# A change to a kernel

A Trainium2 kernel in raw Bass. Each change is traced through the code before it is run; then its result is given, and at the end why.

## The inputs

From the reference program:

~~~python
D_MODEL = 1024
BATCH = 1
SEQ = 512
DEPTH = 1
DEC_BATCH = 8
DEC_SEQ = 8
PAST_LEN = 4096
PAGE_SIZE = 128
POOL_WIDTH = D_MODEL
POOL_WINDOWS = (2, 4, 8, 16)
POOL_GROUPS = len(POOL_WINDOWS)
POOL_GROUP_DIM = POOL_WIDTH // POOL_GROUPS
POOL_BUF = max(POOL_WINDOWS) - 1
LRU_WIDTH = D_MODEL
LRU_HEADS = 8
LRU_HEAD_DIM = LRU_WIDTH // LRU_HEADS
CONV_WIDTH = 4
LRU_C = 8.0
N_BRANCH = 2
IN_WIDTH = POOL_WIDTH + 2 * LRU_WIDTH + N_BRANCH * D_MODEL
PEER_HEADS = 8
PEER_NKEYS = 128
PEER_EXPERTS = PEER_NKEYS * PEER_NKEYS
PEER_TOPK = 16
PEER_DKEY = 256
PEER_DHALF = PEER_DKEY // 2
PEER_BLOCK = 256
NORM_EPS = 1e-6
F32 = jnp.float32
kernel_name = "hybrid_pool_rglru_peer_adaln_step"
~~~

The reference program's inputs, by name, type and shape:

~~~text
x_prompt: float32 [1, 512, 1024]
x_sample: float32 [8, 8, 1024]
c_prompt: float32 [1, 1024]
c_sample: float32 [8, 1024]
state_pool: float32 [1, 8, 15, 1024]
state_conv: float32 [1, 8, 3, 1024]
state_lru: float32 [1, 8, 1024]
norm1: float32 [1, 1024]
norm2: float32 [1, 1024]
w_ada: float32 [1, 1024, 6144]
b_ada: float32 [1, 6144]
w_in: float32 [1, 1024, 5120]
b_gate: float32 [1, 2048]
pool_mix: float32 [1, 4, 256, 256]
pool_scale: float32 [1, 1024]
conv_w: float32 [1, 4, 1024]
conv_b: float32 [1, 1024]
w_rg: float32 [1, 8, 128, 128]
b_rg: float32 [1, 1024]
w_ig: float32 [1, 8, 128, 128]
b_ig: float32 [1, 1024]
lru_lambda: float32 [1, 1024]
w_branch_a: float32 [1, 1024, 1024]
w_branch_b: float32 [1, 1024, 1024]
w_out: float32 [1, 1024, 1024]
w_q: float32 [1, 1024, 2048]
sub_keys: float32 [1, 8, 2, 128, 128]
expert_u: float32 [1, 16384, 1024]
expert_v: float32 [1, 16384, 1024]
final_norm: float32 [1024]
~~~

## The kernel

This version passes the check below. Parts that the changes do not touch are left out, as marked.

~~~python
from contextlib import ExitStack
import concourse.bass as bass
from concourse import mybir
P = 128
D = 1024
KT = D // P
SEQ, SB, ST = 512, 8, 8
NS = SB * ST
NR = SB + 1
WINDOWS = (2, 4, 8, 16)
PB = max(WINDOWS) - 1
CW = 4
CB = CW - 1
HEADS, NKEYS, TOPK = 8, 128, 16
SLOTS = HEADS * TOPK
EPS = 1e-6
LOWEST = -3.0e38
GROUP_P = (128, 384)
GROUP_S = (NS, 0)
N_MAX = max(GROUP_P)
TILES = 5
TILE_STEPS = (4, 8, 8, 8, 8)
STEP0 = (0, 4, 12, 20, 28)
# ... lines 24 to 31 stand in the diff
ALU, ACT, AX = mybir.AluOpType, mybir.ActivationFunctionType, mybir.AxisListType
# ... lines 33 to 39 stand in the diff
        return [(("ss1", "ss2")[b], g, 0)]
    if kind in GROUPED:
        name, count = GROUPED[kind]
        return [(name, g, b * count + i) for i in range(count)]
    return [unit] if kind in PER else []
def group_tiles(g):
    return (0, 1) if g == 0 else (2, 3, 4)
def mixer_units(g):
    units = [("square", g, 0), ("norm", g, 0)] + [("xb", g, c) for c in range(8)] + [("yb", g, 0), ("yb", g, 1)]
    units += [("rgig", g, q) for q in range(4)]
    for q in range(4):
        units += [("yb", g, c) for c in range(2 + 2 * q, 4 + 2 * q) if c < 8] + [("lru", g, q)]
    units += [("u", g, c) for c in range(8)] + [("mg", g, c) for c in range(8)]
    units += [("mix", g, q) for q in range(4)] + [("mg", g, c) for c in range(8, 16)]
# ... lines 54 to 64 stand in the diff
        place = max(place, first + int(before * (last - first) / total))
        if sum(len(products_of(u)) for u in places[place] + [unit]) > NBANK:
            place += 1
        places[place].append(unit)
        before += max(weight_of(unit), 0.01)
def deal(units, places, first, last):
    for n, unit in enumerate(units):
        places[first + n * (last - first) // len(units)].append(unit)
def staggered(places, between):
    s, before = [], []
    for n, units in enumerate(places):
        assert sum(len(products_of(u)) for u in units) <= NBANK
        s += between(n, 0) + [("read",) + u for u in before] + [("make",) + u for u in units] + between(n, 1)
        before = units
# ... lines 79 to 92 stand in the diff
    def pair_entries(steps):
        def between(n, after):
            t, i = steps[n // PAIRS]
            out = [(("pair", "sum")[after], "pair", t, (i, n % PAIRS))]
            if after and n % PAIRS == PAIRS - 1 and i == TILE_STEPS[t] - 1:
                out += [("both", "final", t, 0)]
            return out
        return between
# ... lines 101 to 113 stand in the diff
PRODUCTS = [p for role, *unit in SCHEDULE if role in ("make", "both") for p in products_of(tuple(unit))]
NUMBER = {p: n for n, p in enumerate(PRODUCTS)}
def nth(product):
    kind, g, i = product
    return g * PER[kind] + i + 1
def weight_blocks():
    blocks = {}
    for role, *unit in SCHEDULE:
        kind, g, b = unit
        if role == "make" and (kind in COLS or kind in ("ada", "rgig", "mix", "keytop")):
            if kind in COLS:
                b = b // 2
            if kind in ("rgig", "mix"):
                b = 0
            blocks[kind, g, b] = products_of(tuple(unit))[-1]
    return list(blocks.items())
BLOCKS = weight_blocks()
BLOCK_NO = {unit: n for n, (unit, _) in enumerate(BLOCKS)}
def trunk(nc, A):
    ctx = ExitStack()
    with ctx:
# ... lines 135 to 140 left out
        NB = KT * N_MAX
        arena = sb("arena", [P, 6 * NB + CEXT + UEXT])
        at, place = 0, {}
        for name, size in (("x", NB), ("h", NB), ("xc", NB), ("gy", NB), ("conv", CEXT), ("i", NB), ("pool", UEXT),
                           ("gb", NB)):
            place[name] = at
            at += size
        def region(name, size):
            return arena[:, place[name]:place[name] + size]
# ... lines 150 to 165 left out
        iota16 = sb("iota16", [P, 16])
# ... lines 167 to 182 left out
        idx0 = sb("idx0", [P, 2, SLOTS], U32)
        gsm0 = sb("gsm0", [P, 2, SLOTS])
        step_idx = sb("step_idx", [P, 2, 2, TOPK], U32)
        dots = sb("dots", [P, TOPK])
# ... lines 187 to 190 left out
        v_sum = ctx.enter_context(nc.psum_tensor("v_sum", [P, D], F32))
        state = tok0[:, 0:2, :].rearrange("p a d -> p (a d)")
        state_pool = state[:, 0:KT * SB * PB].rearrange("p (k b t) -> p k b t", k=KT, b=SB)
        s1 = KT * SB * PB
        state_conv = state[:, s1:s1 + KT * SB * CB].rearrange("p (k b t) -> p k b t", k=KT, b=SB)
        s2 = s1 + KT * SB * CB
        state_lru = state[:, s2:s2 + KT * SB].rearrange("p (k b) -> p k b", k=KT)
# ... lines 198 to 212 stand in the diff
            return tok0[:, t, :] if t < 2 else region("conv", NB)[:, (t - 2) * D:(t - 1) * D]
        def x1_rows(t):
            return tok0[:, 2 + t, :] if t < 2 else region("i", NB)[:, (t - 2) * D:(t - 1) * D]
        const_in, c_in, bias_in, norm_in, x_in, state_in = (sem(x) for x in (
            "const_in", "c_in", "bias_in", "norm_in", "x_in", "state_in"))
        weight_in = [sem(f"weight_in{i}") for i in range(NW)]
        ready = {k: sem(f"{k}_ready") for k in PER}
        taken = {k: sem(f"{k}_taken") for k in PER}
        silu_done, zeros_done, square_done, std_done, h_scaled, h_prompt, h_sample = (sem(x) for x in (
            "silu_done", "zeros_done", "square_done", "std_done", "h_scaled", "h_prompt", "h_sample"))
        ms_done, conv_done, sqrt_done, scan_done, gy_done, pooled_done, exp_done, centered = (
            sem(x) for x in ("ms_done", "conv_done", "sqrt_done", "scan_done", "gy_done",
                             "pooled_done", "exp_done", "centered"))
        dve_step, coef_done, idx_done, rates_done = (sem(x) for x in ("dve_step", "coef_done", "idx_done", "rates_done"))
        u_in = [sem(f"u_in{i}") for i in range(NU)]
        v_in = [sem(f"v_in{i}") for i in range(NV)]
        u_free, v_free, idx_copied, dots_done, gelu_done, wts_done, scaled_done, paired_done = (sem(x) for x in (
# ... lines 230 to 233 left out
        def sizes(g):
            return GROUP_S[g], GROUP_P[g], GROUP_S[g] + GROUP_P[g]
        def conv_ext(g):
            s, p, n = sizes(g)
            w = (s // ST) * (ST + CB) + p + CB
            rows = region("conv", KT * w).rearrange("p (k w) -> p k w", k=KT)
            smp = rows[:, :, 0:w - p - CB].rearrange("p k (b t) -> p k b t", t=ST + CB) if s else None
            return smp, rows[:, :, w - p - CB:w]
        def pool_ext(g):
            s, p, n = sizes(g)
            w = (s // ST) * (ST + PB) + p + PB
            rows = region("pool", KT * w).rearrange("p (k w) -> p k w", k=KT)
            smp = rows[:, :, 0:w - p - PB].rearrange("p k (b t) -> p k b t", t=ST + PB) if s else None
            return rows, smp, rows[:, :, w - p - PB:w]
        def queries(g):
            n = sizes(g)[2] + GROUP_S[g]
# ... lines 250 to 255 stand in the diff
            sp.dma_start(c_t[:, :, :], A["c_t"]).then_inc(c_in, 16)
            sp.dma_start(b_ada, A["b_ada"][:, 0:5 * D].broadcast_to([NR, 5 * D])).then_inc(bias_in, 16)
            sp.dma_start(g2_rows[:, :], A["b_ada"][:, 5 * D:].broadcast_to([NR, D])).then_inc(bias_in, 16)
            def load_weights(n):
                unit, _ = BLOCKS[n]
                kind, g, b = unit
                if n >= NW:
                    last = BLOCKS[n - NW][1]
                    sp.wait_ge(ready[last[0]], nth(last))
                slot = weights[:, n % NW, :]
                if kind == "rgig":
                    dst = slot.rearrange("p (a h n) -> p a h n", a=2, h=HEADS)
                    sp.dma_start(dst[:, 0], A["w_rg"]).then_inc(weight_in[n % NW], 16)
# ... lines 269 to 276 stand in the diff
                else:
                    name = {"ada": "w_ada", "bb": "w_branch_b", "ba": "w_branch_a", "out": "w_out", "q": "w_q"}.get(kind, "w_in")
                    c = (COLS.get(kind, 0) + b) * WB
                    src = A[name][:, :, c:c + WB]
                    dst = slot.rearrange("p (k n) -> p k n", k=KT)
                sp.dma_start(dst, src).then_inc(weight_in[n % NW], 16)
            for n in range(len(BLOCKS)):
                load_weights(n)
                if n == 2:
                    sp.dma_start(cols("x", 0), A["x_t0"]).then_inc(x_in, 16)
                    sp.dma_start(state_pool, A["state_pool_t"]).then_inc(state_in, 16)
                    sp.dma_start(state_conv, A["state_conv_t"]).then_inc(state_in, 16)
                    sp.dma_start(state_lru, A["state_lru_t"]).then_inc(state_in, 16)
                if BLOCKS[n][0] == ("xb", 1, 0):
                    sp.wait_ge(ready["tok"], nth(("tok", 1, 3)))
                    sp.dma_start(cols("x", 1), A["x_t1"]).then_inc(x_in, 16)
            sp.wait_ge(tails, 2 * 4)
            sp.dma_start(A["conv_p"], conv_tail[:, :, :]).then_inc(out_done, 16)
            sp.dma_start(A["pool_p"], pool_tail[:, :, :]).then_inc(out_done, 16)
            sp.dma_start(A["lru_p"], lru_tail[:, :]).then_inc(out_done, 16)
# ... lines 297 to 301 left out
        def _(pool):
# ... lines 303 to 305 left out
            def take_indices(t, i, table, par):
                nc.gpsimd.tensor_copy(step_idx[:, table, par, :], idx_of(t)[:, bass.ds(i * TOPK, TOPK)]).then_inc(idx_copied, 1)
            def fetch(table, par, k):
                rows, slots, free, landed, source = ((u_rows, NU, u_free, u_in, A["expert_u"]),
                                                     (v_rows, NV, v_free, v_in, A["expert_v"]))[table]
                pool.wait_ge(free, 1)
                pool.sem_inc(free, -1)
# ... lines 313 to 316 left out
            def fetch_step(u_step, v_step, odd, number):
# ... lines 318 to 320 left out
                pool.wait_ge(idx_copied, number * 2 + (3 if u_step else 2))
                for k in range(0, TOPK, 2):
                    if u_step:
                        fetch(0, 1 - odd, k)
                        fetch(0, 1 - odd, k + 1)
                    fetch(1, odd, k)
                    fetch(1, odd, k + 1)
            def following(t, i):
# ... lines 329 to 349 stand in the diff
                            fetch_step((t, i + 1), (t, i), (STEP0[t] + first + j) % 2, two * 2 + (STEP0[t] + first + j))
                    if (end - first) % 2:
                        fetch_step((t, end), (t, end - 1), (STEP0[t] + end - 1) % 2, STEP0[t] + end - 1)
        @block.tensor
        def _(pe):
            done = [0]
            def begin(product):
                n = NUMBER[product]
                assert n == done[0]
                done[0] += 1
                if n >= NBANK:
                    old = PRODUCTS[n - NBANK]
                    pe.wait_ge(taken[old[0]], nth(old))
                return banks[n % NBANK]
            def block_of(unit):
                n = BLOCK_NO[unit]
                seen = sum(16 * (1 + (u[0] == "rgig")) for m, (u, _) in enumerate(BLOCKS[:n + 1]) if m % NW == n % NW)
                pe.wait_ge(weight_in[n % NW], seen)
                return weights[:, n % NW, :]
            def finish(ins, product):
                ins.then_inc(ready[product[0]], 1)
            def ada(i):
# ... lines 372 to 375 left out
                for k in range(KT):
                    ins = nc.tensor.matmul(bank[0:NR, 0:WB], silu_c[:, k, :], w[:, k, :], start=k == 0, stop=k == KT - 1)
# ... lines 378 to 415 left out
            def lru_gates(g, q):
# ... lines 417 to 419 left out
                for c in (2 * q, 2 * q + 1):
                    pe.wait_ge(conv_done, g * KT + c + 1)
                    for a in range(2):
                        product = ("rgig", g, 2 * c + a)
                        bank = begin(product)
                        finish(nc.tensor.matmul(bank[:, 0:n], w[:, a, c, :], xc[:, c, :], start=True, stop=True), product)
            def mix(g, q):
# ... lines 427 to 430 left out
                for j in range(2):
                    product = ("mix", g, 2 * q + j)
                    bank = begin(product)
                    for k in range(2):
                        ins = nc.tensor.matmul(bank[:, 0:n], w[:, q, k, j * P:(j + 1) * P], pooled[:, 2 * q + k, :], start=k == 0, stop=k == 1)
# ... lines 436 to 438 left out
            def token_rows(t):
                g = int(t >= 2)
                for i in range(4):
                    product = ("tok", t, i)
                    src = cols(("h", "x")[i // 2], g)
# ... lines 444 to 448 left out
                    for j in range(4):
                        k = 4 * (i % 2) + j
                        if t:
                            lo = first_col(t, NS)
                            tile = src[:, k, lo:lo + P]
                        else:
# ... lines 455 to 472 stand in the diff
                m = rows_of(t)
                if first:
                    pe.wait_ge(norm_in, 16)
                    if t:
                        pe.wait_ge(v_read, t)
                for j in range(2):
                    ins = nc.tensor.matmul(v_sum[0:m, j * 512:(j + 1) * 512], zeros[:, 0:m], final_norm[0:1, 0:512], start=first, stop=not first)
                if not first:
                    ins.then_inc(v_tile, 1)
            def sum_pairs(t, number, pairs):
                m = rows_of(t)
                add = ident2[:, :] if t == 0 else ident[:, :]
                for j in pairs:
                    pe.wait_ge(paired_done, number * PAIRS + (j + 1))
                    row = v_rows[:, (2 * j + 1) % NV, :]
                    for half in (slice(0, 512), slice(512, D)):
                        nc.tensor.matmul(v_sum[0:m, half], add, row[:, half], start=False, stop=False).then_inc(v_free, 1)
            for role, kind, g, b in SCHEDULE:
                if kind == "loop":
                    first, end = b
# ... lines 493 to 501 left out
                        finish(nc.tensor.matmul(bank[:, 0:512], select[:, int(g > 0), :], g2_rows[:, i * 512:(i + 1) * 512], start=True, stop=True), ("g2", g, i))
# ... lines 503 to 525 left out
        def _(act):
            for dst, name in ((vecs, "vecs"), (ident, "ident"), (ident2, "ident2"), (select, "select"), (inv_count, "inv_count"), (iota16, "iota16")):
                act.dma_start(dst[:], A[name]).then_inc(const_in, 16)
            act.wait_ge(c_in, 16)
            nc.scalar.activation(silu_c[:, :, :], c_t[:, :, :], ACT.Silu).then_inc(silu_done, 1)
            act.wait_ge(centered, 1)
            nc.scalar.activation(sp_tmp[:, 1, :], sp_tmp[:, 0, :], ACT.Exp).then_inc(exp_done, 1)
            def take(product):
                act.wait_ge(ready[product[0]], nth(product))
                return banks[NUMBER[product] % NBANK]
            def square(g, b):
# ... lines 537 to 544 stand in the diff
                    nc.scalar.activation(sq[:, k, :], x[:, k, :], ACT.Square).then_inc(square_done, 1)
            def norm(g, which):
                s, p, n = sizes(g)
                h = cols("h", g)
                act.wait_ge(ms_done, 2 * g + which + 1)
                nc.scalar.activation(rstd[:, 0:n], ms[:, 0:n], ACT.Sqrt).then_inc(std_done, 1)
                act.wait_ge(coef_done, 3)
                act.wait_ge(h_scaled, 2 * g + which + 1)
                for k in range(KT):
                    nc.scalar.activation(h[:, k, s:n], h[:, k, s:n], ACT.Identity, scale=coef[:, which, k, SB:NR],
                                         bias=mod_t[:, 24 * which + k, SB:NR]).then_inc(h_prompt, 1)
            def columns(kind, g, c):
                s, p, n = sizes(g)
                if kind not in ("bb", "ba", "out"):
                    bank = take((kind, g, c))
# ... lines 560 to 566 stand in the diff
                    elif kind == "u":
                        rows, smp, prm = pool_ext(g)
                        if s:
                            nc.scalar.activation(smp[:, c, :, PB:], bank[:, 0:NS].rearrange("p (b t) -> p b t", b=SB), ACT.Copy)
                        nc.scalar.activation(prm[:, c, PB:], bank[:, s:n], ACT.Copy).then_inc(taken[kind], 1)
                    elif kind == "yb":
                        nc.scalar.activation(cols("gy", g)[:, c, :], bank[:, 0:n], ACT.Gelu_apprx_tanh).then_inc(taken[kind], 1)
                    elif kind == "mg":
# ... lines 575 to 578 left out
                        dst = cols(("conv", "gb")[c // 8], g)[:, c % 8, :]
                        nc.scalar.activation(dst, bank[:, 0:n], ACT.Sigmoid, bias=vec(("b_gate_a", "b_gate_b")[c // 8])[:, c % 8:c % 8 + 1]).then_inc(taken[kind], 1)
                    elif kind == "q":
# ... lines 582 to 584 left out
                        at = NS if s else 0
                        nc.scalar.activation(q[:, c, at:], bank[:, 0:n], ACT.Copy).then_inc(taken[kind], 1)
# ... lines 587 to 602 left out
            def mix(g, q):
                n = sizes(g)[2]
                z = cols("pool", g)
                for c in (2 * q, 2 * q + 1):
# ... lines 607 to 609 left out
                    nc.scalar.activation(z[:, c, :], bank[:, 0:n], ACT.Copy, scale=vec("pool_scale")[:, c:c + 1]).then_inc(taken["mix"], 1)
            def token_rows(t):
                for i in range(4):
# ... lines 613 to 615 left out
                        act.wait_ge(pooled_done, 4)
                        act.wait_ge(out_done, 16 * 3)
                    if i == 0 and t == 2:
                        act.wait_ge(taken["ba"], nth(("ba", 1, 7)))
# ... lines 620 to 629 stand in the diff
                act.wait_ge(wts_done, number + 1)
            def scale_pair(number, j):
                k = 2 * j + 1
                row = v_rows[:, k % NV, :]
                act.wait_ge(v_in[k % NV], number * (16 * TOPK // NV) + 16 * (k // NV + 1))
                nc.scalar.activation(row, row, ACT.Copy, scale=wts[:, k:k + 1]).then_inc(scaled_done, 1)
            def final(t):
# ... lines 637 to 644 left out
            for role, kind, g, b in SCHEDULE:
                if kind == "loop":
                    first, end = b
# ... lines 648 to 690 left out
        def _(dve):
# ... lines 692 to 694 left out
            def link(ins):
                steps[0] += 1
                ins.then_inc(dve_step, 1)
                dve.wait_ge(dve_step, steps[0])
# ... lines 699 to 701 left out
            def take(product):
                dve.wait_ge(ready[product[0]], nth(product))
                return banks[NUMBER[product] % NBANK]
# ... lines 705 to 719 left out
            def begin():
                dve.wait_ge(const_in, 16 * N_CONST)
                lam = vec("lru_lambda")
                link(V.tensor_scalar(sp_tmp[:, 0, :], lam, -1.0, None, ALU.mult))
                V.tensor_tensor(sp_tmp[:, 0, :], sp_tmp[:, 0, :], lam, ALU.min).then_inc(centered, 1)
                V.memset(dots[:, :], 0.0).then_inc(u_free, NU)
                V.memset(gelus[:, :], 0.0).then_inc(v_free, NV)
                dve.wait_ge(bias_in, 32)
                softplus()
            def ada(i):
                bank = take(("ada", 0, i))
                if i < 20:
                    dst = mod_rows[:, i * WB:(i + 1) * WB]
                    bias = b_ada[:, i * WB:(i + 1) * WB]
                else:
                    dst = bias = g2_rows[:, (i - 20) * WB:(i - 19) * WB]
                V.tensor_tensor(dst, bank[0:NR, 0:WB], bias, ALU.add).then_inc(taken["ada"], 1)
            def coefficients():
                dve.wait_ge(taken["modT"], 1)
                for which in range(2):
# ... lines 740 to 742 left out
                    ins = V.tensor_tensor(coef[:, which, :, :], coef[:, which, :, :], norm_w, ALU.mult)
# ... lines 744 to 746 left out
            def norm(g, which):
# ... lines 748 to 751 left out
                V.tensor_scalar(ms[:, 0:n], bank[:, 0:n], 1.0 / D, EPS, ALU.mult, ALU.add).then_inc(taken[("ss1", "ss2")[which]], 1)
                dve.wait_ge(taken[("ss1", "ss2")[which]], g + 1)
                dve.sem_inc(ms_done, 1)
                dve.wait_ge(std_done, m + 1)
# ... lines 756 to 761 stand in the diff
                    link(V.tensor_tensor(hs, hs, over_time(coef[:, which, :, 0:SB]), ALU.mult))
                    link(V.tensor_tensor(hs, hs, over_time(mod_t[:, 24 * which:24 * which + 8, 0:SB]), ALU.add))
                    if which:
                        twice = h[:, :, 0:NS].rearrange("p k (o n) -> p k o n", o=1).broadcast_to([P, KT, 2, NS])
                        link(V.tensor_copy(h_twice.rearrange("p k (o n) -> p k o n", o=2), twice))
                    dve.sem_inc(h_sample, 1)
                else:
                    dve.sem_inc(h_sample, 1)
                if which == 0:
                    smp, prm = conv_ext(g)
                    rows, psmp, pprm = pool_ext(g)
                    if g:
                        link(V.tensor_copy(pprm[:, :, 0:PB], pool_tail[:, :, :]))
                    else:
                        dve.wait_ge(state_in, 48)
                        dve.wait_ge(ready["modT"], 1)
# ... lines 778 to 781 left out
            def conv(g, c):
# ... lines 783 to 838 left out
            def pooling(g, q):
# ... lines 840 to 858 left out
                if s:
# ... lines 860 to 864 left out
                    inv = inv_count[:, q:q + 1, :].broadcast_to([P, 2, 16])
# ... lines 866 to 870 left out
                if q == 3:
                    dve.sem_inc(tails, 2)
            def gated(kind, g, c):
                s, p, n = sizes(g)
                ga, gb, x = cols("conv", g), cols("gb", g), cols("x", g)
                if kind == "ba" and c == 0:
                    dve.wait_ge(taken["mg"], nth(("mg", g, 15)))
                bank = take((kind, g, c))
                if kind == "ba":
                    V.tensor_tensor(ga[:, c, :], ga[:, c, :], bank[:, 0:n], ALU.mult).then_inc(taken[kind], 1)
                elif kind == "bb":
                    link(V.tensor_tensor(gb[:, c, :], gb[:, c, :], bank[:, 0:n], ALU.mult))
                    dve.wait_ge(taken["ba"], nth(("ba", g, c)))
                    V.tensor_tensor(gb[:, c, :], gb[:, c, :], ga[:, c, :], ALU.add).then_inc(taken[kind], 1)
                else:
                    if s:
                        gate = over_time(mod_t[:, 16 + c:17 + c, 0:SB])
                        tmp = small[:, 0:NS].rearrange("p (o b t) -> p o b t", o=1, b=SB)
                        link(V.tensor_tensor(tmp, bank[:, 0:NS].rearrange("p (o b t) -> p o b t", o=1, b=SB), gate, ALU.mult))
# ... lines 890 to 976 stand in the diff
                dve.wait_ge(u_in[k % NU], number * (16 * TOPK // NU) + 16 * (k // NU + 1))
                ins = V.tensor_tensor_reduce(out=row, in0=row, in1=h2_rows(t), scale=1.0, scalar=0.0, op0=ALU.mult, op1=ALU.add,
                                             accum_out=dots[:, k:k + 1])
                ins.then_inc(u_free if k < TOPK - 1 else dots_done, 1)
                if k == TOPK - 1:
                    dve.wait_ge(dots_done, number + 1)
                    dve.sem_inc(u_free, 1)
            def weigh(t, i, number):
                if t or i:
                    dve.wait_ge(paired_done, number * PAIRS)
                dve.wait_ge(gelu_done, number + 1)
# ... lines 988 to 999 left out
            def final(t):
# ... lines 1001 to 1003 left out
                for i in range(2):
                    bank = take(("g2", t, i))
                    half = slice(i * 512, (i + 1) * 512)
                    mark(V.tensor_tensor(y[:, half], y[:, half], bank[0:m, :], ALU.mult), taken["g2"], nth(("g2", t, i)))
# ... lines 1008 to 1010 left out
                dve.sem_inc(ymean, 1)
# ... lines 1012 to 1015 left out
                V.scalar_tensor_tensor(out=y, in0=y, scalar=fin[0:m, 3:4], in1=final_norm[0:m, :], op0=ALU.mult, op1=ALU.mult).then_inc(yready, 1)
            begin()
            for role, kind, g, b in SCHEDULE:
                if kind == "loop":
                    first, end = b
# ... lines 1021 to 1023 left out
                elif role == "pair":
                    i, j = b
                    next_tile = g if i + 1 < TILE_STEPS[g] else g + 1 if g + 1 < TILES else None
                    pair(g, i, STEP0[g] + i, j, next_tile)
# ... lines 1028 to 1034 stand in the diff
                elif kind == "modT":
                    coefficients()
                elif kind == "norm":
                    norm(g, b)
# ... lines 1039 to 1057 left out
def kernel(x_prompt, x_sample, c_prompt, c_sample, state_pool, state_conv, state_lru, norm1, norm2, w_ada, b_ada,
# ... lines 1059 to 1066 left out
    def rows(a):
# ... lines 1068 to 1096 left out
    A, launched = {}, {}
# ... lines 1098 to 1100 left out
        A[name] = nc.dram_tensor("in_" + name, a.shape, mybir.dt.from_np(a.dtype), kind="ExternalInput").ap()
    for name, shape in OUTPUTS.items():
        A[name] = nc.dram_tensor("out_" + name, shape, F32, kind="ExternalOutput").ap()
    for name in ("w_ada", "w_in", "w_branch_a", "w_branch_b", "w_out", "w_q"):
        A[name] = A[name].rearrange("(k p) n -> p k n", p=P)
# ... lines 1106 to 1115 left out
~~~

## The check

Each version is built for the chip and then run in the instruction-level simulator with its race detector on. The run must end, and the outputs must be finite and agree with the reference within bounds. A version can fail by a data race, a semaphore race, a deadlock, NaN or inf, wrong values, a read of memory that it has not written, or a refusal by the build. The simulator fills memory that was never written with NaN and refuses most reads of bytes that still belong to an earlier tile. The race detector takes semaphore waits and drains, with what follows from them, as order. Queue order serves between TensorE's matmuls and transposes, except in the row-tile case below; on another engine it does not order a compute instruction's write after an earlier compute instruction's read, whatever the distance. It also counts as data races, when nothing orders them, two engines on one PSUM bank and 32-partition quadrant, reads included; two matmuls from different row tiles of one tiling mode into one bank and quadrant; and two Pool instructions in which different Q7 cores both read or both write the same 16 partitions, the cores being counted from each operand's start partition. A wait on an engine's compute instruction covers its earlier compute instructions. Most reads of SBUF or PSUM bytes last written under another tensor's name are refused, padding included.

## Change 1, to the kernel above

~~~diff
--- before.py
+++ after.py
@@ -24,8 +24,8 @@
 WB = 256
 NW, NU, NV, NBANK = 3, 4, 8, 6
 PAIRS = TOPK // 2
-PEELED = 5
-CHOICE_PLACES, DENSE_PLACES, TOK_PLACES = 26, 80, 84
+PEELED = {2: 7, 3: 5, 4: 0}
+CHOICE_PLACES, DENSE_PLACES, TOK_PLACES = 10, 80, 83
 VEC = ("norm1", "norm2", "pool_scale", "conv_b", "b_rg", "b_ig", "lru_lambda",
        "conv_w0", "conv_w1", "conv_w2", "conv_w3", "b_gate_a", "b_gate_b")
 F32, U32 = mybir.dt.float32, mybir.dt.uint32
@@ -33,7 +33,7 @@
 PER = {"ada": 24, "modT": 1, "ss1": 1, "xb": 8, "rgig": 16, "yb": 8, "u": 8, "mix": 8, "mg": 16, "bb": 8,
        "ba": 8, "out": 8, "ss2": 1, "q": 16, "tok": 4, "score": 4, "g2": 2}
 COLS = {"xb": 4, "u": 0, "yb": 8, "mg": 12, "bb": 0, "ba": 0, "out": 0, "q": 0}
-GROUPED = {"rgig": ("rgig", 4), "mix": ("mix", 2), "tok": ("tok", 4), "keytop": ("score", 2), "final": ("g2", 2)}
+GROUPED = {"rgig": ("rgig", 4), "mix": ("mix", 2), "tok": ("tok", 4), "keytop": ("score", 1), "final": ("g2", 2)}
 def products_of(unit):
     kind, g, b = unit
     if kind == "norm":
@@ -54,11 +54,13 @@
     units += [(k, g, c) for k in ("ba", "bb") for c in range(8)]
     for c in range(8):
         units += [("out", g, c), ("square", g, 1 + c)]
-    return units + [("norm", g, 1)] + [("q", g, c) for c in range(16)]
-def choice_units(t, z):
-    return [("keytop", t, z), ("pairtop", t, z), ("number", t, z)]
+    return units + [("norm", g, 1)]
+def query_units(g):
+    return [("q", g, c) for c in range(16)]
+def choice_units(t, y):
+    return [("keytop", t, y), ("pairtop", t, y), ("number", t, y)]
 def weight_of(unit):
-    return {"ada": 0.5, "tok": 0.5, "keytop": 0.5, "rgig": 0.8, "mix": 0.8}.get(unit[0], float(len(products_of(unit))))
+    return {"ada": 0.5, "tok": 0.5, "keytop": 0.3, "rgig": 0.8, "mix": 0.8}.get(unit[0], float(len(products_of(unit))))
 def spread(units, places, first, last):
     total, before, place = sum(max(weight_of(u), 0.01) for u in units), 0.0, first
     for unit in units:
@@ -79,14 +81,19 @@
     return s + [("read",) + u for u in before]
 def schedule():
     start = [[("ada", 0, i)] for i in range(20)] + [[("modT", 0, 0)]] + [[u] for u in mixer_units(0)]
-    start += [[("tok", t, 0)] for t in group_tiles(0)] + [[u] for u in choice_units(0, 0)]
-    s = staggered(start, lambda n, after: []) + [("both", "dots", 0, 0)]
+    start += [[("tok", t, 0)] for t in group_tiles(0)] + [[u] for u in query_units(0)[:5]]
+    for queries, chosen in zip((query_units(0)[5:9], query_units(0)[9:13], query_units(0)[13:]), choice_units(0, 0)):
+        start += [[u] for u in queries] + [[chosen]]
+    s = staggered(start, lambda n, after: [])
+    second = [[u] for u in choice_units(0, 1)] + [[]]
+    s += staggered(second, lambda n, after: [] if after else [("dots", "dots", 0, n)])
     steps = [(t, i) for t in group_tiles(0) for i in range(TILE_STEPS[t])]
     places = [[] for _ in range(PAIRS * len(steps))]
-    deal(choice_units(0, 1) + choice_units(1, 0) + choice_units(1, 1), places, 0, CHOICE_PLACES)
+    later = [u for t, y in ((0, 2), (0, 3), (1, 0), (1, 1), (1, 2), (1, 3)) for u in choice_units(t, y)]
+    deal(later, places, 0, CHOICE_PLACES)
     for i in range(4):
-        places[2 * i + 1].append(("ada", 0, 20 + i))
-    spread(mixer_units(1), places, CHOICE_PLACES, DENSE_PLACES)
+        places[i].append(("ada", 0, 20 + i))
+    spread(mixer_units(1) + query_units(1), places, CHOICE_PLACES, DENSE_PLACES)
     deal([("tok", t, 0) for t in group_tiles(1)], places, DENSE_PLACES, TOK_PLACES)
     deal(choice_units(2, 0), places, TOK_PLACES, PAIRS * (len(steps) - 1))
     deal(choice_units(2, 1), places, PAIRS * (len(steps) - 1), len(places))
@@ -101,13 +108,14 @@
     s += staggered(places, pair_entries(steps))
     for t in group_tiles(1):
         last = TILE_STEPS[t] - 1
-        if t + 1 < TILES:
-            steps = [(t, i) for i in range(PEELED)]
-            places = [[] for _ in range(PAIRS * PEELED)]
-            deal(choice_units(t + 1, 0) + choice_units(t + 1, 1), places, 0, len(places))
-            s += staggered(places, pair_entries(steps)) + [("both", "loop", t, (PEELED, last))]
-        else:
-            s += [("both", "loop", t, (0, last))]
+        if PEELED[t]:
+            steps = [(t, i) for i in range(PEELED[t])]
+            places = [[] for _ in range(PAIRS * PEELED[t])]
+            chosen = [(2, 2), (2, 3)] if t == 2 else []
+            deal([u for n, y in chosen + [(t + 1, y) for y in range(4)] for u in choice_units(n, y)], places, 0, len(places))
+            s += staggered(places, pair_entries(steps))
+        if PEELED[t] < last:
+            s += [("both", "loop", t, (PEELED[t], last))]
         s += staggered([[] for _ in range(PAIRS)], pair_entries([(t, last)]))
     return s
 SCHEDULE = schedule()
@@ -198,15 +206,14 @@
         pool_s = tok0[:, 2, 0:KT * SB * PB].rearrange("p (k b t) -> p k b t", k=KT, b=SB)
         ms, rstd = (region("gb", 2 * N_MAX)[:, i * N_MAX:(i + 1) * N_MAX] for i in range(2))
         h_twice = region("gb", 2 * N_MAX + KT * P)[:, 2 * N_MAX:].rearrange("p (k n) -> p k n", k=KT)
-        choice = region("pool", 12 * SLOTS).rearrange("p (a s) -> p a s", s=SLOTS)
-        top_i = choice[:, 0:2, :].bitcast(U32).rearrange("p a (h k) -> p (a h) k", k=TOPK)
-        best_j = choice[:, 2, :].bitcast(U32).rearrange("p (h k) -> p h k", k=TOPK)
-        part_u = choice[:, 3:5, :].bitcast(U32)
-        exps = choice[:, 5, :]
+        kept = region("pool", 12 * SLOTS).rearrange("p (a s) -> p a s", s=SLOTS)
+        rows_g0 = region("i", 6 * SLOTS).rearrange("p (a s) -> p a s", s=SLOTS)
         def idx_of(t):
-            return idx0[:, t, :] if t < 2 else choice[:, 4 + t, :].bitcast(U32)
+            return idx0[:, t, :] if t < 2 else kept[:, 4 + t, :].bitcast(U32)
         def gsm_of(t):
-            return gsm0[:, t, :] if t < 2 else choice[:, 7 + t, :]
+            return gsm0[:, t, :] if t < 2 else kept[:, 7 + t, :]
+        def exps_of(t):
+            return (rows_g0 if t < 2 else kept)[:, 5, :]
         def vec(name):
             return vecs[:, VEC.index(name), :]
         def h2_rows(t):
@@ -250,6 +257,8 @@
             return arena[:, place["xc"]:place["xc"] + 2 * KT * n].rearrange("p (k n) -> p k n", k=2 * KT)
         def by_seq(view):
             return view[:, :, 0:NS].rearrange("p k (b t) -> p k b t", b=SB)
+        def quarter(n):
+            return range(n * TOPK // 4, (n + 1) * TOPK // 4)
         block = ctx.enter_context(nc.Block())
         @block.sync
         def _(sp):
@@ -269,8 +278,8 @@
                     sp.dma_start(dst[:, 1], A["w_ig"]).then_inc(weight_in[n % NW], 16)
                     return
                 if kind == "keytop":
-                    half = HEADS * NKEYS
-                    src, dst = A["keys_t"][:, b * half:(b + 1) * half], slot[:, 0:half]
+                    n_cols = 4 * NKEYS
+                    src, dst = A["keys_t"][:, b * n_cols:(b + 1) * n_cols], slot[:, 0:n_cols]
                 elif kind == "mix":
                     src = A["pool_mix"]
                     dst = slot.rearrange("p (g k n) -> p g k n", g=4, k=2)
@@ -329,21 +338,22 @@
                 return (t, i + 1) if i + 1 < TILE_STEPS[t] else (t + 1, 0) if t + 1 < TILES else None
             for role, kind, t, i in SCHEDULE:
                 if kind == "dots":
-                    pool.wait_ge(idx_done, 1)
-                    take_indices(0, 0, 0, 0)
-                    pool.wait_ge(idx_copied, 1)
-                    for k in range(TOPK):
+                    if t == i:
+                        pool.wait_ge(idx_done, 1)
+                        take_indices(0, 0, 0, 0)
+                        pool.wait_ge(idx_copied, 1)
+                    for k in quarter(i):
                         fetch(0, 0, k)
                 if role == "pair" and i[1] == 0:
                     i = i[0]
                     number = STEP0[t] + i
                     after = following(t, i)
-                    if after and after[1] % (TILE_STEPS[after[0]] // 2) == 0:
-                        pool.wait_ge(idx_done, 2 * after[0] + 1 + 2 * after[1] // TILE_STEPS[after[0]])
+                    if after and after[1] % (TILE_STEPS[after[0]] // 4) == 0:
+                        pool.wait_ge(idx_done, 4 * after[0] + 1 + 4 * after[1] // TILE_STEPS[after[0]])
                     fetch_step(after, (t, i), number % 2, number)
                 if kind == "loop":
                     first, end = i
-                    pool.wait_ge(idx_done, 2 * t + 2)
+                    pool.wait_ge(idx_done, 4 * t + 4)
                     with pool.Fori(0, (end - first) // 2) as two:
                         for j in range(2):
                             i = two * 2 + (first + j)
@@ -455,18 +465,16 @@
                             tile = h_twice[:, k, :] if i < 2 else src[:, k, 0:NS]
                         ins = nc.tensor.transpose(bank[0:tile.shape[1], j * P:(j + 1) * P], tile, ident[:, :])
                     finish(ins, product)
-            def scores(t, z):
+            def scores(t, y):
                 g = int(t >= 2)
-                keys = block_of(("keytop", t, z)).rearrange("p (h n) -> p h n", h=2 * HEADS)
+                keys = block_of(("keytop", t, y))[:, 0:4 * NKEYS].rearrange("p (h n) -> p h n", h=4)
                 q = queries(g)
                 lo = first_col(t, P) if t else 0
-                pe.wait_ge(taken["q"], nth(("q", g, 15)))
-                for i in (2 * z, 2 * z + 1):
-                    product = ("score", t, i)
-                    bank = begin(product)
-                    for j in range(4):
-                        ins = nc.tensor.matmul(bank[:, j * P:(j + 1) * P], q[:, 4 * i + j, lo:lo + P], keys[:, 4 * (i - 2 * z) + j, :], start=True, stop=True)
-                    finish(ins, product)
+                pe.wait_ge(taken["q"], nth(("q", g, 4 * y + 3)))
+                bank = begin(("score", t, y))
+                for j in range(4):
+                    ins = nc.tensor.matmul(bank[:, j * P:(j + 1) * P], q[:, 4 * y + j, lo:lo + P], keys[:, j, :], start=True, stop=True)
+                finish(ins, ("score", t, y))
             def rows_of(t):
                 return NS if t == 0 else P
             def open_sum(t, first):
@@ -537,8 +545,6 @@
                 x, sq = cols("x", g), cols("pool", g)
                 if b == 0:
                     act.wait_ge(x_in, 16 * (g + 1))
-                    if g:
-                        act.wait_ge(idx_done, 4)
                 else:
                     act.wait_ge(taken["out"], nth(("out", g, b - 1)))
                 for k in range(KT) if b == 0 else (b - 1,):
@@ -560,7 +566,7 @@
                     if kind == "xb":
                         smp, prm = conv_ext(g)
                         if c == 0 and g:
-                            act.wait_ge(taken["bb"], nth(("bb", g - 1, 7)))
+                            act.wait_ge(idx_done, 8)
                         if s:
                             nc.scalar.activation(smp[:, c, :, CB:], bank[:, 0:NS].rearrange("p (b t) -> p b t", b=SB), ACT.Copy)
                         nc.scalar.activation(prm[:, c, CB:], bank[:, s:n], ACT.Copy).then_inc(taken[kind], 1)
@@ -620,10 +626,10 @@
                     dst = (h2_rows, x1_rows)[i // 2](t)
                     m = NS if t == 0 and i >= 2 else P
                     nc.scalar.activation(dst[0:m, (i % 2) * 512:(i % 2 + 1) * 512], bank[0:m, :], ACT.Copy).then_inc(taken["tok"], 1)
-            def softmax_exp(t, z):
-                act.wait_ge(centered, 2 * t + z + 2)
-                half = exps[:, z * SLOTS // 2:(z + 1) * SLOTS // 2]
-                nc.scalar.activation(half, half, ACT.Exp).then_inc(exp_done, 1)
+            def softmax_exp(t, y):
+                act.wait_ge(centered, 4 * t + y + 2)
+                part = exps_of(t)[:, y * 2 * TOPK:(y + 1) * 2 * TOPK]
+                nc.scalar.activation(part, part, ACT.Exp).then_inc(exp_done, 1)
             def gelu(number):
                 act.wait_ge(dots_done, number + 1)
                 nc.scalar.activation(gelus[:, :], dots[:, :], ACT.Gelu_apprx_tanh).then_inc(gelu_done, 1)
@@ -756,6 +762,8 @@
                 link(V.reciprocal(rstd[:, 0:n], rstd[:, 0:n]))
                 r = rstd[:, 0:n].rearrange("p (o n) -> p o n", o=1).broadcast_to([P, KT, n])
                 dve.wait_ge(x_in, 16 * (g + 1))
+                if g and which == 0:
+                    dve.wait_ge(ready["q"], nth(("q", 0, 15)))
                 mark(V.tensor_tensor(h, x, r, ALU.mult), h_scaled, m + 1)
                 if s:
                     hs = by_seq(h)
@@ -890,87 +898,101 @@
                         link(V.tensor_tensor(x[:, c, 0:NS], x[:, c, 0:NS], small[:, 0:NS], ALU.add))
                     V.scalar_tensor_tensor(out=x[:, c, s:n], in0=bank[:, s:n], scalar=mod_t[:, 16 + c, SB:NR], in1=x[:, c, s:n],
                                            op0=ALU.mult, op1=ALU.add).then_inc(taken[kind], 1)
-            scratch_h, scratch_gb = region("h", NB), region("gb", NB)
-            cand = scratch_h[:, 0:2048]
-            less = scratch_gb[:, 0:2048]
-            less4 = scratch_h[:, 2048:2560].rearrange("p (i n) -> p i n", i=4)
-            top_v = scratch_h[:, 2560:2816].rearrange("p (h k) -> p h k", h=16)
-            top_f = scratch_h[:, 2816:3072].rearrange("p (h k) -> p h k", h=16)
-            best_v = scratch_gb[:, 2048:2176].rearrange("p (h k) -> p h k", h=8)
-            part_f = [scratch_gb[:, 2176 + 128 * i:2304 + 128 * i] for i in range(2)]
-            chosen = [scratch_gb[:, 2432 + 128 * i:2560 + 128 * i] for i in range(2)]
-            sums8 = scratch_gb[:, 2688:2696]
+            H2 = 2
+            def scratch(t):
+                area, rows = (region("conv", NB), rows_g0) if t < 2 else (region("h", NB), kept)
+                sizes = dict(cand=512, less=512, less4=512, top_v=256, top_f=256, best_v=SLOTS, part_f=2 * SLOTS,
+                             chosen=2 * SLOTS, sums8=HEADS)
+                at, out = 0, {}
+                for name, size in sizes.items():
+                    out[name] = area[:, at:at + size]
+                    at += size
+                for name in ("top_v", "top_f"):
+                    out[name] = out[name].rearrange("p (h k) -> p h k", h=2 * HEADS)
+                out["best_v"] = out["best_v"].rearrange("p (h k) -> p h k", h=HEADS)
+                out["less4"] = out["less4"].rearrange("p (i n) -> p i n", i=4)
+                for name in ("part_f", "chosen"):
+                    out[name] = out[name].rearrange("p (a s) -> p a s", a=2)
+                out["top_i"] = rows[:, 0:2, :].bitcast(U32).rearrange("p a (h k) -> p (a h) k", k=TOPK)
+                out["best_j"] = rows[:, 2, :].bitcast(U32)
+                out["part_u"] = rows[:, 3:5, :].bitcast(U32)
+                return out
             def batch(instructions):
                 for ins in instructions:
                     ins.then_inc(dve_step, 1)
                     steps[0] += 1
                 dve.wait_ge(dve_step, steps[0])
-            def key_tops(t, z):
-                if z == 0 and t in (0, 2):
-                    dve.wait_ge(ready["tok"], nth(("tok", 1 if t == 0 else 4, 3)))
-                for i in (2 * z, 2 * z + 1):
-                    bank = take(("score", t, i))
-                    s = [bank[:, j * P:(j + 1) * P] for j in range(4)]
-                    hp = range(4 * i, 4 * i + 4)
-                    batch(V.max(top_v[:, h, 0:8], s[j]) for j, h in enumerate(hp))
-                    batch(V.max_index(top_i[:, h, 0:8], top_v[:, h, 0:8], s[j]) for j, h in enumerate(hp))
-                    batch(V.match_replace(less4[:, j, :], top_v[:, h, 0:8], s[j], LOWEST) for j, h in enumerate(hp))
-                    dve.sem_inc(taken["score"], 1)
-                    batch(V.max(top_v[:, h, 8:16], less4[:, j, :]) for j, h in enumerate(hp))
-                    batch(V.max_index(top_i[:, h, 8:16], top_v[:, h, 8:16], less4[:, j, :]) for j, h in enumerate(hp))
-            H4 = HEADS // 2
+            def key_tops(t, y):
+                w = scratch(t)
+                top_v, top_i, less4 = w["top_v"], w["top_i"], w["less4"]
+                if y == 0 and t == 2:
+                    dve.wait_ge(ready["tok"], nth(("tok", 4, 3)))
+                bank = take(("score", t, y))
+                s = [bank[:, j * P:(j + 1) * P] for j in range(4)]
+                hp = range(4 * y, 4 * y + 4)
+                batch(V.max(top_v[:, h, 0:8], s[j]) for j, h in enumerate(hp))
+                batch(V.max_index(top_i[:, h, 0:8], top_v[:, h, 0:8], s[j]) for j, h in enumerate(hp))
+                batch(V.match_replace(less4[:, j, :], top_v[:, h, 0:8], s[j], LOWEST) for j, h in enumerate(hp))
+                dve.sem_inc(taken["score"], 1)
+                batch(V.max(top_v[:, h, 8:16], less4[:, j, :]) for j, h in enumerate(hp))
+                batch(V.max_index(top_i[:, h, 8:16], top_v[:, h, 8:16], less4[:, j, :]) for j, h in enumerate(hp))
             def grid_of(x):
-                return x[:, 0:H4 * TOPK * TOPK].rearrange("p (h k m) -> p h k m", h=H4, k=TOPK)
+                return x.rearrange("p (h k m) -> p h k m", h=H2, k=TOPK)
             def down(x):
-                return x.rearrange("p h (k o) -> p h k o", o=1).broadcast_to([P, H4, TOPK, TOPK])
+                return x.rearrange("p h (k o) -> p h k o", o=1).broadcast_to([P, H2, TOPK, TOPK])
             def across(x):
-                return x.rearrange("p h (o k) -> p h o k", o=1).broadcast_to([P, H4, TOPK, TOPK])
-            def pair_tops(t, z):
-                halves = top_v.rearrange("p (h a) k -> p h a k", a=2)[:, z * H4:(z + 1) * H4]
-                link(V.tensor_tensor(grid_of(cand), down(halves[:, :, 0, :]), across(halves[:, :, 1, :]), ALU.add))
-                c = [cand[:, 256 * h:256 * h + 256] for h in range(H4)]
-                l = [less[:, 256 * h:256 * h + 256] for h in range(H4)]
-                v = [best_v[:, z * H4 + h, :] for h in range(H4)]
-                j = [best_j[:, z * H4 + h, :] for h in range(H4)]
-                batch(V.max(v[h][:, 0:8], c[h]) for h in range(H4))
-                batch(V.max_index(j[h][:, 0:8], v[h][:, 0:8], c[h]) for h in range(H4))
-                batch(V.match_replace(l[h], v[h][:, 0:8], c[h], LOWEST) for h in range(H4))
-                batch(V.max(v[h][:, 8:16], l[h]) for h in range(H4))
-                batch(V.max_index(j[h][:, 8:16], v[h][:, 8:16], l[h]) for h in range(H4))
-            def numbers(t, z):
-                mine = slice(z * H4 * TOPK, (z + 1) * H4 * TOPK)
-                heads = slice(z * H4, (z + 1) * H4)
-                top = best_v[:, heads, 0:1].broadcast_to([P, H4, TOPK])
-                e3 = exps[:, mine].rearrange("p (h k) -> p h k", h=H4)
+                return x.rearrange("p h (o k) -> p h o k", o=1).broadcast_to([P, H2, TOPK, TOPK])
+            def pair_tops(t, y):
+                w = scratch(t)
+                heads = range(y * H2, (y + 1) * H2)
+                halves = w["top_v"].rearrange("p (h a) k -> p h a k", a=2)[:, y * H2:(y + 1) * H2]
+                link(V.tensor_tensor(grid_of(w["cand"]), down(halves[:, :, 0, :]), across(halves[:, :, 1, :]), ALU.add))
+                c, l = ([w[x][:, 256 * h:256 * h + 256] for h in range(H2)] for x in ("cand", "less"))
+                v = [w["best_v"][:, h, :] for h in heads]
+                j = [w["best_j"][:, h * TOPK:(h + 1) * TOPK] for h in heads]
+                batch(V.max(v[h][:, 0:8], c[h]) for h in range(H2))
+                batch(V.max_index(j[h][:, 0:8], v[h][:, 0:8], c[h]) for h in range(H2))
+                batch(V.match_replace(l[h], v[h][:, 0:8], c[h], LOWEST) for h in range(H2))
+                batch(V.max(v[h][:, 8:16], l[h]) for h in range(H2))
+                batch(V.max_index(j[h][:, 8:16], v[h][:, 8:16], l[h]) for h in range(H2))
+            def numbers(t, y):
+                w = scratch(t)
+                mine = slice(y * H2 * TOPK, (y + 1) * H2 * TOPK)
+                heads = slice(y * H2, (y + 1) * H2)
+                best_v, sums8 = w["best_v"], w["sums8"]
+                top = best_v[:, heads, 0:1].broadcast_to([P, H2, TOPK])
+                exps = exps_of(t)[:, mine]
+                e3 = exps.rearrange("p (h k) -> p h k", h=H2)
                 V.tensor_tensor(e3, best_v[:, heads, :], top, ALU.subtract).then_inc(centered, 1)
-                bj = choice[:, 2, mine].bitcast(U32)
-                tops = top_f.rearrange("p (h a) k -> p h a k", a=2)[:, heads]
+                bj, part_u, part_f = w["best_j"][:, mine], w["part_u"], w["part_f"]
+                halves = slice(2 * y * H2, 2 * (y + 1) * H2)
                 batch([V.tensor_scalar(part_u[:, 0, mine], bj, 4, None, ALU.logical_shift_right),
                        V.tensor_scalar(part_u[:, 1, mine], bj, 15, None, ALU.bitwise_and),
-                       V.tensor_copy(top_f[:, 2 * z * H4:2 * (z + 1) * H4, :], top_i[:, 2 * z * H4:2 * (z + 1) * H4, :])])
-                batch([V.tensor_copy(part_f[a][:, mine], part_u[:, a, mine]) for a in range(2)])
-                count = iota16[:, :].rearrange("p (h k m) -> p h k m", h=1, k=1).broadcast_to([P, H4, TOPK, TOPK])
+                       V.tensor_copy(w["top_f"][:, halves, :], w["top_i"][:, halves, :])])
+                link(V.tensor_copy(part_f[:, :, mine], part_u[:, :, mine]))
+                count = iota16[:, :].rearrange("p (h k m) -> p h k m", h=1, k=1).broadcast_to([P, H2, TOPK, TOPK])
+                tops = w["top_f"].rearrange("p (h a) k -> p h a k", a=2)[:, heads]
+                cand, less = grid_of(w["cand"]), grid_of(w["less"])
                 for a in range(2):
-                    want = down(part_f[a][:, mine].rearrange("p (h k) -> p h k", h=H4))
-                    link(V.tensor_tensor(grid_of(cand), count, want, ALU.is_equal))
-                    link(V.tensor_tensor(grid_of(less), grid_of(cand), across(tops[:, :, a, :]), ALU.mult))
-                    link(V.reduce_sum(chosen[a][:, mine].rearrange("p (h k) -> p h k", h=H4), grid_of(less), axis=AX.X))
-                first, second = (chosen[a][:, mine] for a in range(2))
+                    want = down(part_f[:, a, mine].rearrange("p (h k) -> p h k", h=H2))
+                    link(V.tensor_tensor(cand, count, want, ALU.is_equal))
+                    link(V.tensor_tensor(less, cand, across(tops[:, :, a, :]), ALU.mult))
+                    link(V.reduce_sum(w["chosen"][:, a, mine].rearrange("p (h k) -> p h k", h=H2), less, axis=AX.X))
+                first, second = (w["chosen"][:, a, mine] for a in range(2))
                 link(V.scalar_tensor_tensor(out=first, in0=first, scalar=float(NKEYS), in1=second, op0=ALU.mult, op1=ALU.add))
-                dve.wait_ge(exp_done, 2 * t + z + 2)
+                dve.wait_ge(exp_done, 4 * t + y + 2)
                 link(V.reduce_sum(sums8[:, heads], e3, axis=AX.X))
                 link(V.reciprocal(sums8[:, heads], sums8[:, heads]))
-                inv = sums8[:, heads].rearrange("p (h o) -> p h o", o=1).broadcast_to([P, H4, TOPK])
+                inv = sums8[:, heads].rearrange("p (h o) -> p h o", o=1).broadcast_to([P, H2, TOPK])
                 if t:
                     batch([V.tensor_copy(idx_of(t)[:, mine], first),
-                           V.tensor_tensor(gsm_of(t)[:, mine].rearrange("p (h k) -> p h k", h=H4), e3, inv, ALU.mult)])
+                           V.tensor_tensor(gsm_of(t)[:, mine].rearrange("p (h k) -> p h k", h=H2), e3, inv, ALU.mult)])
                 else:
                     link(V.tensor_tensor(e3, e3, inv, ALU.mult))
-                    steps2 = slice(z * 2 * TOPK, (z + 1) * 2 * TOPK)
-                    for odd, rows in ((0, slice(0, NS)), (1, slice(NS, P))):
-                        batch([V.tensor_copy(dst[rows, 0, steps2].rearrange("p (h k) -> p h k", h=2),
-                                             src.rearrange("p (h a k) -> p h a k", a=2, k=TOPK)[rows, :, odd, :])
-                               for dst, src in ((idx0, first), (gsm0, exps[:, mine]))])
+                    step = slice(y * TOPK, (y + 1) * TOPK)
+                    batch(V.tensor_copy(dst[rows, 0, step], src[rows, odd * TOPK:(odd + 1) * TOPK])
+                          for odd, rows in ((0, slice(0, NS)), (1, slice(NS, P)))
+                          for dst, src in ((idx0, first), (gsm0, exps)))
                 dve.sem_inc(idx_done, 1)
             def dot(t, number, k):
                 row = u_rows[:, k % NU, :]
@@ -1028,7 +1050,7 @@
                 elif role in ("make", "sum"):
                     continue
                 elif kind == "dots":
-                    for k in range(TOPK):
+                    for k in quarter(b):
                         dot(0, 0, k)
                 elif kind == "ada":
                     ada(b)
~~~

### Trace

1. Hunks in order.
 - Constants: `PEELED` per tile, `CHOICE_PLACES` 10, `TOK_PLACES` 83.
 - `GROUPED`: a keytop makes one score product.
 - Unit builders: queries are separated, and choices run over y = 0..3.
 - `schedule()`: queries of group 0 come after tok, dots are cut in quarters, choices are redistributed.
 - Tail schedule: the loop becomes optional.
 - Views: `kept` in region "pool", `rows_g0` in region "i", `exps_of`.
 - `quarter`.
 - SP: 512-column key blocks.
 - Pool: `idx_done` counts.
 - PE: `scores` with one bank.
 - ACT: `square` loses its `idx_done` wait, `xb` waits `idx_done` 8, `softmax_exp` uses new counts.
 - DVE: `norm` gains a wait on q, scratch moves by tile, choice work is in quarters, dots are in quarters.

2. Shapes. `scratch` adds 3·512 + 2·256 + 128 + 2·256 + 8 = 2696 columns, and NB = 8·384 = 3072. `grid_of` needs 2·16·16 = 512. `top_v` is 16×16. `best_v` is 8×16, `less4` 4×128, `part_f` 2×128. `rows_g0` has 6 rows, used up to index 5. `kept` has 12, with indices 6..8 and gsm 9..11. The local name `sizes` stays inside `scratch`. All fit.

3. Scores. For y = 3 the columns are 1536..2047 of the 16·128 keys, q indices are 12..15, and the wait is g·16+16. For y = 0 it is g·16+4, covering q 0..3. Product number is 4t+y+1 under `PER["score"] = 4`, and DVE increments `taken["score"]` once per y after `match_replace` has been waited for by `batch`. Later reads use `less4`, not the bank. The bank reuse is ordered.

4. Weight slots, NW = 3. Near q 8 the blocks run q4(8,9), keytop, q5(10,11), q6(12,13). q6 reuses q4's slot and waits for q 9, which PE makes before q 10. SP can load q5 before that. No circle. The x_t1 load waits for tok(1,3), made long before; its block's predecessor three back is a keytop of tile 1, made before place 10.

5. Centred and exp counts. `begin()` gives `centered` 1 and ACT's first Exp gives `exp_done` 1; then t=0,y=0 waits 2, and t=1,y=3 waits 9 = 1 + 8. `idx_done` after (t,y) is 4t+y+1. Pool for `after` = (0,1): 4//4 = 1, wait 0+1+1 = 2. For (1,0) wait 5. For (2,2): 8+1+1 = 10. For (2,6): 12. A quarter is 32 slots, two steps of 16; for tile 0 it is one step since rows are halved. Does the tile 0 copy match? Step y takes heads 2y and 2y+1 by `odd*TOPK`, the same pairing as the old `(h a k)` form. Values match.

6. Are the indices in time? `later` has 18 units over 10 places: number(0,2) at 1, number(0,3) at 2, number(1,3) at 17·10//18 = 9. Pool wants 3 at place 8 and 5 at place 24. Tile 2: (2,0) in 83..87, (2,1) in 88..95. Peeled tile 2 has 18 units over 56: number(2,2) at 6, needed at step 3 (place 24); number(2,3) at 15, needed at place 40; number(3,0) at 24, needed at the last step; number(3,3) at 52. Since 7 < 7 is false no loop is made, and the last step follows. Tile 3: 12 units over 40, the last at 36, then the loop (5,7) waits 16, which is met, and the last step waits 17. Tile 4: loop (0,7) waits 20. No starvation.

7. Dots. Entries are ("dots","dots",0,n), so Pool has t = 0, i = n, and takes indices only at n = 0. Quarters give k 0..3 up to 12..15. DVE reaches `elif kind == "dots"` since the role is neither make nor sum. `number(0,1)` is read at n = 3, before the pairs. `dots_done` comes only at k = 15. Pool reads idx0 columns 0..15 while DVE writes 16..31: disjoint. `dot` has no wait on tok; DVE's wait on `exp_done` for (0,0) covers ACT's earlier tok copies, and those still precede the number unit. Ordered.

8. Region "conv" as scratch for t < 2. Its former content is gate a, last read by DVE in bb; later waits on ss2's `taken` cover it. Next writers: DVE conv(1,0), after number(1,3) in DVE order with `batch` waits, and ACT `xb(1,0)`, which waits `idx_done` 8. The removed bb wait is implied by that. ACT reaches xb only after softmax(1,3) in its own order, so the wait is reachable.

9. Region "i". ACT's next write is the rgig work of group 1, after xb's wait, so `exps` of tile 1 is done. Region "pool": `square(1,0)` lost its wait. Does any t < 2 choice data remain there? No, idx0/gsm0 and `rows_g0` hold it. The former PE reader of sq is ss2 of group 0, covered by ACT's `ms_done` wait in norm(0,1).

10. Region "h". DVE no longer waits for tok in tile 0, and needs none as scratch left h. norm(1,0) writes h: PE's q reads are closed by `dve.wait_ge(ready["q"], nth(("q", 0, 15)))`, tok's reads by `x_in` 32 behind SP's tok wait. From t = 2 the scratch is h and `ready["tok"]` (4,3) covers PE's group 1 reads, q included.

11. xc/gy hold queries of group 0. DVE's conv for group 1 follows its takes of all scores; ACT's yb(1) follows `idx_done` 8. Region gb: `ms`/`rstd` use 0..767 and `h_twice` starts at 768; mg gates come after ACT took every q(0).

12. Group 0's tok now precedes its q. Does PE wait for h and `h_twice` there? Lines 444 to 448 in PE `token_rows` are left out; the printed code cannot show whether a wait on `h_prompt` and `h_sample` stands there or was inherited from q. This remains open.

13. Bank limits. The dense part has about 106 products over 70 places, thinner than before. Tok places hold 4 plus at most a straggler, keytop 1. In choice places an ada and two keytops make at most 3. The assertion of 6 holds.

14. DVE neighbours. `e3` is written, then only other views until `exp_done`. `part_f[:, :, mine]` is one linked copy after `part_u`'s batch. Partition slices start at 0 and 64, with both sides equal. Legal.

15. Weighing. Every count, reuse and deadline traced closes. The riskiest new access is tok's read of h ahead of q in group 0, whose wait is unseen. Among visible ones it is the scratch in "conv", closed by `act.wait_ge(idx_done, 8)`. The forecast is a pass, with a data race at tok as the main alternative.

Verdict before the run: it passes the check (chance of passing: 75 in 100).

### Result

The version passed the check.

## Why change 1 passed

A near version deadlocked:

~~~text
DeadlockException: Deadlock detected!
simulate(): machine quiescent with 22 timeline(s) still parked — deadlock:
  core 0 I-10620: parked on SemWait { wait: SyncWait { sync_type: semaphore, id: 156, ant_name: Some("exp_done"), wait_mode: sem_ge_imm, wait_value: Some(2), wait_reg: None }, receive_overhead_ns: 7 }
  core 0 I-182: parked on SemWait { wait: SyncWait { sync_type: semaphore, id: 124, ant_name: Some("score_ready"), wait_mode: sem_ge_imm, wait_value: Some(2), wait_reg: None }, receive_overhead_ns: 0 }
[cut]
~~~

From that version to this one:

~~~diff
--- before.py
+++ after.py
@@ -131,6 +131,4 @@
         if role == "make" and (kind in COLS or kind in ("ada", "rgig", "mix", "keytop")):
             if kind in COLS:
-                b = b // 2
-            if kind == "keytop":
                 b = b // 2
             if kind in ("rgig", "mix"):
@@ -281,6 +279,6 @@
                     return
                 if kind == "keytop":
-                    half = HEADS * NKEYS
-                    src, dst = A["keys_t"][:, b * half:(b + 1) * half], slot[:, 0:half]
+                    n_cols = 4 * NKEYS
+                    src, dst = A["keys_t"][:, b * n_cols:(b + 1) * n_cols], slot[:, 0:n_cols]
                 elif kind == "mix":
                     src = A["pool_mix"]
@@ -470,5 +468,5 @@
             def scores(t, y):
                 g = int(t >= 2)
-                keys = block_of(("keytop", t, y // 2)).rearrange("p (h n) -> p h n", h=2 * HEADS)
+                keys = block_of(("keytop", t, y))[:, 0:4 * NKEYS].rearrange("p (h n) -> p h n", h=4)
                 q = queries(g)
                 lo = first_col(t, P) if t else 0
@@ -476,5 +474,5 @@
                 bank = begin(("score", t, y))
                 for j in range(4):
-                    ins = nc.tensor.matmul(bank[:, j * P:(j + 1) * P], q[:, 4 * y + j, lo:lo + P], keys[:, 4 * (y % 2) + j, :], start=True, stop=True)
+                    ins = nc.tensor.matmul(bank[:, j * P:(j + 1) * P], q[:, 4 * y + j, lo:lo + P], keys[:, j, :], start=True, stop=True)
                 finish(ins, ("score", t, y))
             def rows_of(t):
~~~

The easiest place to break is the weight slot that holds tile 0's first key block. From q 8 on, the blocks run q(8,9), keytop(0,0), q(10,11), q(12,13), q(14,15). With `NW` = 3, q(14,15) takes the keytop block's slot, and SP first waits on `sp.wait_ge(ready[last[0]], nth(last))`. In this version `blocks[kind, g, b]` keeps one block per y, so the wait is for score(0,0), value 1. PE makes that score before q 14.

The near version had `b = b // 2` for keytop. One block served y = 0 and 1, and its last product became score(0,1), value 2. PE makes score(0,1) only after q 14 and q 15, whose weights SP had not loaded. The message shows this: I-182 is parked on `score_ready` 2. The wait on `exp_done` 2 is DVE's `4 * t + y + 2` in `numbers(0, 0)`. It likely starves because ACT must take q 14 and q 15 before `softmax_exp(0, 0)`.

The 512-column load and `keys[:, j, :]` follow from one block per y. The rule comes from the code, and the message confirms it.

On a chip. No chip run of this version is shown, and a pass in the simulator leaves that open.

The trace in hindsight. The forecast was right. Step 4 came closest, but near q 8 it followed only q(12,13) into the slot of q(8,9). The keytop block's own slot, reused three blocks later by q(14,15), was not traced, so "No circle" was right but not shown. The recounts in steps 2, 5, 6 and 13 hold: 2696 columns, `exp_done` 9, numbers at places 6, 15, 24 and 52, 106 products. Step 12 rested on left-out lines in PE `token_rows`; the pass settles that doubt for the simulator only.

To carry over. When units that share a weight block are spread apart in the schedule, find the block loaded `NW` places later and check that the last user of the shared block does not come after products that need the new one.
